# A change to a kernel

A Trainium2 kernel in raw Bass. Each change is traced through the code before it is run; then its result is given, and at the end why.

## The inputs

From the reference program:

~~~python
D_MODEL = 1024
BATCH = 1
SEQ = 256
DEPTH = 1
D_MIX = D_MODEL
CONV_CH = D_MIX // 2
CONV_WIDTH = 31
FOX_HEADS = 8
FOX_HEAD_DIM = 64
FOX_WIDTH = FOX_HEADS * FOX_HEAD_DIM
Q_BLOCK = 128
N_MEM = 256
MEM_HEADS = 4
MEM_HEAD_DIM = 128
MEM_INNER = MEM_HEADS * MEM_HEAD_DIM
D_FF = 4 * D_MODEL
EPS = 1e-6
NEG_INF = -1e30
IN_COLS = 2 * CONV_CH + 3 * FOX_WIDTH + FOX_HEADS
N_META = 16
D_MIX_2 = 2 * D_MODEL
SSD_HEAD_DIM = 64
SSD_HEADS = 24
D_SSD = SSD_HEADS * SSD_HEAD_DIM
SSD_GROUPS = 4
SSD_STATE = 128
SSD_CONV = 4
SSD_CHUNK = 128
D_XBC = D_SSD + 2 * SSD_GROUPS * SSD_STATE
D_SC = D_MIX_2 - D_SSD
SC_CONV = 3
D_IN = D_SSD + D_XBC + SSD_HEADS + 3 * D_SC
PEER_HEADS = 8
PEER_KEYS = 128
PEER_EXPERTS = PEER_KEYS * PEER_KEYS
PEER_TOPK = 16
PEER_QDIM = 256
PEER_HALF = PEER_QDIM // 2
PEER_BLOCK = 512
_drawn_inputs = setup_inputs
def setup_inputs(seed=0):
    out = dict(first_inputs(seed))
    for name, value in second_inputs(seed + 1).items():
        if name != "x":
            out[name + "_2"] = value
    return out
def setup_inputs(seed=0):
    import zlib
    import numpy as np
    out = dict(_drawn_inputs(seed))
    spreads = {}
    factors = {'conv_ln_b': 3.039, 'conv_ssd_b_2': 4.47, 'd_skip_2': 4.028, 'g_ffn_2': 3.04}
    for name, (base, spread) in spreads.items():
        noise = np.random.default_rng([zlib.crc32(name.encode()), seed]).standard_normal(out[name].shape)
        drawn = base * np.exp(spread * noise) if base else spread * noise
        out[name] = __import__('jax').numpy.asarray(drawn.astype(out[name].dtype))
    for name, factor in factors.items():
        out[name] = (out[name] * factor).astype(out[name].dtype)
    return out
~~~

## The kernel

This version passes the check below. Parts that the changes do not touch are left out, as marked.

~~~python
from contextlib import ExitStack
import numpy as np
import concourse.bass as bass
from concourse import mybir
P = 128
F32 = mybir.dt.float32
F32R = mybir.dt.float32r
U32 = mybir.dt.uint32
BF16 = mybir.dt.bfloat16
ACT = mybir.ActivationFunctionType
ALU = mybir.AluOpType
AX_X = mybir.AxisListType.X
D = 1024
KT = D // P
T = 256
TT = T // P
EPS = 1e-6
NEG = -1e30
SLOTS = 4
BLK = 1024
# ... lines 21 to 24 left out
FF_CHUNKS = 4 * D // P
META = 16
# ... lines 27 to 34 left out
PEER_H, TOPK, KEYS = 8, 16, 128
HK = PEER_H * TOPK
HALF = KEYS // 2
# ... lines 38 to 40 left out
STREAM = {}
N_BLOCKS = 0
for _name, _n in (("ag", 8), ("qk", 8), ("v", 4), ("mk", 4), ("mv", 4), ("wout", 8), ("mq", 4), ("mo", 4),
                  ("mlp", 2 * FF_CHUNKS), ("xbc", XBC_T), ("sc", 3 * SC_T), ("z", 12), ("wout2", 16),
                  ("wq", 16), ("peer", 2 * KEYS)):
    STREAM[_name] = N_BLOCKS
    N_BLOCKS += _n
GAINS = 6
COL = {}
N_COLS = 0
# ... lines 51 to 55 left out
N_ROWS = 0
# ... lines 57 to 66 left out
class Steps:
    def __init__(self, eng, sem):
        self.eng, self.sem, self.n = eng, sem, 0
    def __call__(self, ins):
        ins.then_inc(self.sem, 1)
        self.n += 1
        return self.n
    def wait(self, n=None):
        self.eng.wait_ge(self.sem, self.n if n is None else n)
def build(nc, stream, gain_cols, cols, rows, post_gains, x, mem, meta, keys_in, out, h2_spill):
    ctx = ExitStack()
    with ctx:
# ... lines 79 to 82 left out
        def sem(name):
            return ctx.enter_context(nc.semaphore(name))
        raw = sb("raw", [P, SLOTS, BLK])
        wh = sb("wh", [P, SLOTS, BLK], F32R)
        wl = sb("wl", [P, SLOTS, BLK], F32R)
        x_at = (nc.sbuf_base + 31) // 32 * 32
        X = sb("X", [P, TT, D])
# ... lines 90 to 99 left out
        gain = sb("gain", [P, GAINS * KT])
# ... lines 101 to 110 left out
        colp = at("colp", [P, N_COLS], 0)
        rowp = at("rowp", [P, N_ROWS], 2304)
        rowg = at("rowg", [P, 3, D], 8768)
        mask = at("mask", [P, 2 * P], 21056)
        memx = at("memx", [P, TT, D], 22080)
# ... lines 116 to 139 left out
        metax = at("metax", [META, D], 124192)
        SCX = at("SCX", [P, 3 * SC_T, TM], 8768)
        SP = at("SP", [P, SC_T, 2 + TM], 21824)
# ... lines 143 to 162 left out
        hid = at("hid", [P, HALF, T], 0)
        gates = at("gates", [P, 2, WIN, T], 65536)
        keys = at("keys", [P, 16, KEYS], 122880)
        SCO = at("SCO", [P, TT, 16, KEYS], 73728)
# ... lines 167 to 179 left out
        hotA2 = at("hotA2", [P, KEYS, BATCH], 120832, BF16)
        hotB2 = at("hotB2", [P, 3, WIN, BATCH], 122880, BF16)
        peer_ah = at("peer_ah", [P, 2, T], 0, F32R, base=x_at)
        peer_al = at("peer_al", [P, 2, T], 2048, F32R, base=x_at)
        hotA = at("hotA", [P, KEYS, BATCH], 4096, BF16, base=x_at)
        numbers = at("numbers", [P, KEYS, BATCH], 6144, BF16, base=x_at)
        hotB = at("hotB", [P, 3, WIN, BATCH], 0, BF16, base=masks_at)
        fin_x = at("fin_x", [P, TT, D], 0)
        fin_g = at("fin_g", [P, D], 8192)
        fin_t = at("fin_t", [P, TT, D], 12288)
        fin_j = at("fin_j", [P, TT, D], 20480)
        Y = ps("Y", [P, TT, D])
        AO = ps("AO", [P, 2, 512])
        M = ps("M", [P, 2, 512])
        THIN = KT * (FOX_H + SSD_H)
        thin_h = at("thin_h", [P, THIN], 0, F32R, base=choice_at)
        thin_l = at("thin_l", [P, THIN], 4 * THIN, F32R, base=choice_at)
        landed = [sem(f"landed{s}") for s in range(SLOTS)]
# ... lines 198 to 204 stand in the diff
        vec_step, act_step, pool_step = sem("vec_step"), sem("act_step"), sem("pool_step")
        norm_ss, norm_rstd, norm_scaled = sem("norm_ss"), sem("norm_rstd"), sem("norm_scaled")
        norm_turned, norm_hi, norm_lo = sem("norm_turned"), sem("norm_hi"), sem("norm_lo")
        v_out, f_prod, mv_out = sem("v_out"), sem("f_prod"), sem("mv_out")
        gate_sig, conv_pad = sem("gate_sig"), sem("conv_pad")
        conv_step, conv_done = sem("conv_step"), sem("conv_done")
        f_z, f_ln, logf, dec_done = sem("f_z"), sem("f_ln"), sem("logf"), sem("dec_done")
        ln_sum, ln_xc, ln_sq, ln_y, ln_silu, ln_hi, ln_lo = (sem(n) for n in (
            "ln_sum", "ln_xc", "ln_sq", "ln_y", "ln_silu", "ln_hi", "ln_lo"))
        at_logit, at_max, at_neg, at_exp, at_inv, at_p = (sem(n) for n in (
            "at_logit", "at_max", "at_neg", "at_exp", "at_inv", "at_p"))
        at_turn, at_pt, at_pv, at_hi, at_lo = (sem(n) for n in ("at_turn", "at_pt", "at_pv", "at_hi", "at_lo"))
        post_ss, post_rstd, post_y, x_ready = sem("post_ss"), sem("post_rstd"), sem("post_y"), sem("x_ready")
        hid_prod, hid_hi, hid_lo = sem("hid_prod"), sem("hid_hi"), sem("hid_lo")
        xconv, xsilu, z_out = sem("xconv"), sem("xsilu"), sem("z_out")
        dt_prod, dt_z, dt_ln, dt_a = sem("dt_prod"), sem("dt_z"), sem("dt_ln"), sem("dt_a")
        sc_y, sc_hi, sc_lo = sem("sc_y"), sem("sc_hi"), sem("sc_lo")
        tr_in, tr_out = sem("tr_in"), sem("tr_out")
        cb_prod, cb_mask, ac_prod, ac_exp = sem("cb_prod"), sem("cb_mask"), sem("ac_prod"), sem("ac_exp")
        xdd_w, xdd_done, xdt_done, xd_done = sem("xdd_w"), sem("xdd_done"), sem("xdt_done"), sem("xd_done")
        st_prod, st_done = sem("st_prod"), sem("st_done")
        au_done, seg_prod, seg_exp, seg_m, y_prod = (sem(n) for n in (
            "au_done", "seg_prod", "seg_exp", "seg_m", "y_prod"))
        off_prod, off_done, y_add, y_gate = sem("off_prod"), sem("off_done"), sem("y_add"), sem("y_gate")
        grp_ss, grp_rstd, grp_y, y_turn, y_hi, y_lo = (sem(n) for n in (
            "grp_ss", "grp_rstd", "grp_y", "y_turn", "y_hi", "y_lo"))
        spilled, s_prod, s_out = sem("spilled"), sem("s_prod"), sem("s_out")
        top_sub, top_exp, top_nat, top_turn, top_T = (sem(n) for n in (
            "top_sub", "top_exp", "top_nat", "top_turn", "top_T"))
        numbered, hot_b, g_prod, g_out = sem("numbered"), sem("hot_b"), sem("g_prod"), sem("g_out")
        ln_var, ln_rstd, fin_rstd = sem("ln_var"), sem("ln_rstd"), sem("fin_rstd")
        fin_in, fin_ss, fin_y, stored = sem("fin_in"), sem("fin_ss"), sem("fin_y"), sem("stored")
        LAST = {k: STREAM[k] + n for k, n in (("qk", 8), ("ag", 8), ("v", 4), ("mk", 4), ("mv", 4), ("wout", 8),
                                              ("mq", 4), ("mo", 4), ("mlp", 2 * FF_CHUNKS), ("xbc", XBC_T),
                                              ("sc", 12), ("z", 12), ("wout2", 16), ("wq", 16),
                                              ("peer", 2 * KEYS))}
        A_BASE = {}
        n_a = 0
        for name, n in (("ag", 8), ("qk", 8), ("mk", 4), ("mq", 4), ("mlp", FF_CHUNKS), ("xbc", XBC_T),
                        ("sc", 12), ("wq", 16), ("peer", KEYS)):
# ... lines 245 to 248 left out
        P0 = STREAM["peer"]
        def down_block(b0, c, n):
            return b0 + 2 * c + 2 if c < n - 1 else b0 + 2 * n - 1
        def pieces(n):
            two = [(X[:, j, :], P, j * P) for j in range(TT)]
            if n == 1:
                return [(memx[:, j, :], P, j * P) for j in range(TT)], mh, ml
            if n == 0 or n in (2, 3, 5):
                return two, xh, xl
            return [(s, r, META + c) for s, r, c in two] + [(metax[:, :], META, 0)], xh, xl
        NORM_TILES = [2, 2, 2, 2, 3, 2]
        units = [("fox", h, j) for h in range(FOX_H) for j in range(TT)]
        fox_units = len(units)
        units += [("mem", h, j) for h in range(MEM_H) for j in range(TT)]
        def unit_keys(u):
            kind, _, j = units[u]
            return P * (j + 1) if kind == "fox" else T
        def unit_dest(u):
            kind, h, j = units[u]
            if kind == "fox":
                r = FOX_D * (h % 2)
                return slice(r, r + FOX_D), mixh[:, CT + h // 2, P * j:P * j + P], mixl[:, CT + h // 2, P * j:P * j + P]
            return slice(0, P), moh[:, h, P * j:P * j + P], mol[:, h, P * j:P * j + P]
# ... lines 272 to 294 stand in the diff
                act.wait_ge(landed[s], (i + b // SLOTS + 1) * 16)
                if not (type(i) is int and 4 * i + b < 4):
                    act.wait_ge(w_used, i * 4 + (b - 3))
                nc.scalar.copy(wh[:, s, :], raw[:, s, :]).then_inc(split_hi, 1)
            def split_ahead(b0, n):
                for j in range(n):
                    split(b0 + 4, j)
            def norm_scale(n, ready=None):
                tiles, _, _ = pieces(n)
                t0 = sum(NORM_TILES[:n])
                for k, (src, r, c) in enumerate(tiles):
                    if ready:
                        ready(k)
                    nc.scalar.activation(xn[0:r, k, :], src, ACT.Square,
                                         accum_out=stat[0:r, k:k + 1]).then_inc(norm_ss, 1)
                for k, (src, r, c) in enumerate(tiles):
                    act.wait_ge(norm_rstd, t0 + k + 1)
                    nc.scalar.activation(xn[0:r, k, :], src, ACT.Copy, scale=stat[0:r, 8 + k:9 + k])\
                        .then_inc(norm_scaled, 1)
            def norm_part(n, k, q):
                tiles, dh, _ = pieces(n)
                _, r, c = tiles[k]
                g = 2 * (sum(NORM_TILES[:n]) + k) + q
                act.wait_ge(norm_turned, g + 1)
                for i in range(4):
                    kt = 4 * q + i
                    ins = nc.scalar.activation(dh[:, kt, c:c + r], M[:, g % 2, P * i:P * i + r], ACT.Copy,
                                               scale=gain[:, n * KT + kt:n * KT + kt + 1])
                ins.then_inc(norm_hi, 1)
            def norm(n, ready=None):
                norm_scale(n, ready)
                for k in range(NORM_TILES[n]):
                    for q in range(2):
                        norm_part(n, k, q)
            def evac(name, j, dest, n=T, scale=1.0, i=0, func=ACT.Copy):
# ... lines 330 to 343 stand in the diff
                split(STREAM["ag"] + 4, j)
            step.eng.wait_ge(a_free, 8)
            nc.scalar.activation(AG[:, CT:, :], AG[:, CT:, :], ACT.Sigmoid).then_inc(gate_sig, 1)
            norm_scale(1, lambda k: act.wait_ge(mem_in, 16) if k == 0 else None)
            for j in range(8):
                evac("qk", j, QK[:, j, :], scale=FOX_D ** -0.5 if j < 4 else 1.0)
                split(STREAM["qk"] + 4, j)
                if 2 <= j < 6:
                    norm_part(1, (j - 2) // 2, j % 2)
            split_ahead(STREAM["v"], 4)
            act.wait_ge(w_used, LAST["v"])
# ... lines 355 to 363 left out
            act.wait_ge(w_used, LAST["mv"])
            nc.scalar.copy(MV[:, :, :], Y[:, 1, :].rearrange("p (j c) -> p j c", j=TT)).then_inc(mv_out, 1)
            def layer_norm(s):
# ... lines 367 to 373 left out
                if s == LN_AT[2]:
                    act.wait_ge(ln_y, 1)
                    for c in range(CT):
                        ins = nc.scalar.activation(SQ[:, c, :], CV[:, c, :], ACT.Silu,
                                                   bias=colp[:, COL["ln_b"] + c:COL["ln_b"] + c + 1],
                                                   scale=colp[:, COL["ln_g"] + c:COL["ln_g"] + c + 1])
# ... lines 380 to 415 left out
            act.wait_ge(w_used, LAST["wout"])
            post(0)
            norm(2, lambda k: act.wait_ge(x_ready, k + 1))
# ... lines 419 to 423 left out
            act.wait_ge(w_used, LAST["mo"])
            post(1)
            norm(3, lambda k: act.wait_ge(x_ready, 2 + k + 1))
            def mlp(name, n, hid, act_, ah, func, base):
                b0 = STREAM[name]
                def hidden(s, i):
                    b = b0 if type(i) is int and i + s == 0 else b0 + 2 * s - 1
                    act.wait_ge(w_used, i * 4 + (b + 1))
# ... lines 432 to 441 left out
                with act.Fori(1, n // 2 - 1) as i:
# ... lines 443 to 448 left out
                for s in range(2):
                    c = 2 * i + s
                    hidden(s, i)
                    if up_block(b0, c) + 4 < N_BLOCKS:
                        split(up_block(b0, c) + 4, 0)
                    high(s, i)
                    if b0 + 2 * c + 4 < N_BLOCKS:
                        split(b0 + 2 * c + 4, 0)
                if b0 + 2 * n - 1 + 4 < N_BLOCKS:
                    split(b0 + 2 * n - 1 + 4, 0)
            mlp("mlp", FF_CHUNKS, mlp_hid, mlp_act, mlp_ah, ACT.Copy, 0)
            post(2)
            def ready4(k):
                if k == TT:
                    act.wait_ge(meta_in, 16)
                else:
                    act.wait_ge(x_ready, 4 + k + 1)
            norm(4, ready4)
# ... lines 467 to 469 left out
            step(nc.scalar.activation(rowp[:, ROW["a_log"]:ROW["a_log"] + SSD_H],
                                      rowp[:, ROW["a_log"]:ROW["a_log"] + SSD_H], ACT.Exp))
# ... lines 472 to 477 left out
            with act.Fori(1, XBC_T // 4) as i:
# ... lines 479 to 486 left out
            with act.Fori(0, SC_T * 3 // 4) as i:
# ... lines 488 to 499 left out
            for j in range(12):
# ... lines 501 to 508 left out
                act.wait_ge(w_used, STREAM["z"] + 4 * g + 4)
# ... lines 510 to 538 left out
            norm(5, lambda k: act.wait_ge(x_ready, 6 + k + 1))
            with act.Fori(0, 4) as i:
# ... lines 541 to 547 left out
            def hidden(c, b, s, i=0):
                act.wait_ge(w_used, i * 4 + (b + 1))
                nc.scalar.activation(hid[:, c, :], AO[:, s % 2, 0:T], ACT.Gelu).then_inc(a_free, 1)
            at_chunk = 0
            for j, until in enumerate(EXP_AT + (HALF,)):
                with act.Fori(at_chunk // 4, until // 4) as i:
                    for s in range(4):
                        hidden(i * 4 + s, P0 + s, s, i)
                        split(P0 + 4, s, i)
# ... lines 557 to 569 left out
            with act.Fori(0, WIN // 2) as i:
                for s in range(2):
                    gates_out(0, 0, i * 2 + s, s)
            def high_part(n, s, slot):
                act.wait_ge(hid_prod, n + (FF_CHUNKS + 1))
                nc.scalar.copy(peer_ah[:, s, :], hid[:, slot, :]).then_inc(hid_hi, 1)
            def both(c, s, i, first):
                high_part(c, s, c)
                if not first:
                    split(P0 + HALF + 3 + 2 * s, 0, i)
                act.wait_ge(hid_lo, c + (FF_CHUNKS + 1))
                split(P0 + HALF + 4 + 2 * s, 0, i)
                nc.scalar.activation(hid[:, c, :], AO[:, s, 0:T], ACT.Gelu).then_inc(a_free, 1)
            for w in range(2):
# ... lines 584 to 588 left out
                with act.Fori(WIN // 2 * w + (w == 0), WIN // 2 * (w + 1)) as i:
# ... lines 590 to 592 left out
            def second(s, i, w):
                c = i * 4 + s
                if not (type(i) is int and c < 2):
                    act.wait_ge(w_used, c + (P0 + 3 * HALF - 1))
                high_part(c + HALF, s % 2, c)
                if not (type(i) is int and (c == 0 or c > HALF - 3)):
                    split(P0 + 3 * HALF + 2 + s, 0, i)
                if w == 2:
                    gates_out(3, 3 * WIN, c, s % 2)
            for i in (0, (1, WIN // 4), (WIN // 4, HALF // 4 - 1), HALF // 4 - 1):
                if type(i) is int:
                    for s in range(4):
                        second(s, i, 3 if i else 2)
                else:
# ... lines 607 to 616 stand in the diff
                                     accum_out=stat[:, 4 + j:5 + j]).then_inc(fin_ss, 1)
            for j in range(TT):
                act.wait_ge(fin_y, 2 + j + 1)
                act.dma_start(out[:, j, :], fin_x[:, j, :]).then_inc(stored, 16)
            act.wait_ge(stored, 32)
        @block.vector
        def _(dve):
            step = Steps(dve, vec_step)
            def split(b0, j, i=0):
                b = b0 + j
                dve.wait_ge(split_hi, i * 4 + (b + 1))
                s = b % SLOTS
                nc.vector.tensor_tensor(wl[:, s, :], raw[:, s, :], wh[:, s, :].bitcast(F32), ALU.subtract)\
                    .then_inc(split_lo, 1)
# ... lines 631 to 633 left out
            def norm_part(n, k, q):
                tiles, dh, dl = pieces(n)
                _, r, c = tiles[k]
                g = 2 * (sum(NORM_TILES[:n]) + k) + q
                dve.wait_ge(norm_hi, g + 1)
                for i in range(4):
                    kt = 4 * q + i
                    ins = nc.vector.scalar_tensor_tensor(
                        out=dl[:, kt, c:c + r], in0=M[:, g % 2, P * i:P * i + r],
                        scalar=gain[:, n * KT + kt:n * KT + kt + 1],
                        in1=dh[:, kt, c:c + r].bitcast(F32), op0=ALU.mult, op1=ALU.subtract)
                ins.then_inc(norm_lo, 1)
            def norm(n):
                for k in range(NORM_TILES[n]):
                    for q in range(2):
                        norm_part(n, k, q)
# ... lines 650 to 659 stand in the diff
            split_ahead(STREAM["ag"], 8)
            dve.wait_ge(gate_sig, 1)
            nc.vector.tensor_tensor(UP[:, :, CONV_W - 1:], AG[:, 0:CT, :], AG[:, CT:, :], ALU.mult)\
                .then_inc(conv_pad, 1)
            dve.wait_ge(conv_pad, 2)
            taps = [(w, c) for w in range(CONV_W) for c in range(CT)]
            def conv(k):
                w, c = taps[k]
                src = UP[:, c, w:w + T]
                if w == 0:
                    nc.vector.tensor_scalar(CV[:, c, :], src, col("conv_w", c * CONV_W), col("conv_b", c),
# ... lines 671 to 676 left out
            done = [0]
            def some_taps(n):
                for k in range(done[0], min(done[0] + n, len(taps))):
                    conv(k)
                done[0] = min(done[0] + n, len(taps))
            for j in range(8):
                split(STREAM["qk"] + 4, j)
                some_taps(3 if 2 <= j < 6 else 5)
                if 2 <= j < 6:
                    norm_part(1, (j - 2) // 2, j % 2)
            for j in range(4):
# ... lines 688 to 694 stand in the diff
            step(nc.vector.tensor_tensor(zf, M[:, 0, 0:16].rearrange("p (j h) -> p j h", j=TT),
                                         bf[:, None, :].to_broadcast([P, TT, FOX_H]), ALU.add))
            step.wait()
            nc.vector.scalar_tensor_tensor(out=z8, in0=zf, scalar=-1.0, in1=zf, op0=ALU.mult, op1=ALU.min)\
                .then_inc(f_z, 1)
            nc.vector.tensor_scalar(zf, zf, 0.0, None, ALU.min).then_inc(f_z, 1)
            some_taps(6)
            dve.wait_ge(f_ln, 1)
            nc.vector.tensor_tensor(zf, zf, z8, ALU.subtract).then_inc(logf, 1)
            for j in range(4):
# ... lines 705 to 736 left out
            def attention(first, last, between=None):
                for s in range(first, last + 4):
# ... lines 739 to 762 left out
                        dve.wait_ge(at_exp, u + 1)
                        nc.vector.reciprocal(stat[:, 22 + u % 2:23 + u % 2], stat[:, 20 + u % 2:21 + u % 2])\
                            .then_inc(at_inv, 1)
                        dve.wait_ge(at_inv, u + 1)
                        nk = unit_keys(u)
                        nc.vector.tensor_scalar(att_p[:, u % 2, 0:nk], att_p[:, u % 2, 0:nk],
                                                stat[:, 22 + u % 2:23 + u % 2], None, ALU.mult).then_inc(at_p, 1)
                    u = s - 3
                    if first <= u < last:
                        rows_, dh, dl = unit_dest(u)
                        dve.wait_ge(at_hi, u + 1)
# ... lines 774 to 779 stand in the diff
                                                   in1=rowg[:, p, :], op0=ALU.mult, op1=ALU.mult)\
                        .then_inc(post_y, 1)
                    dve.wait_ge(post_y, 2 * p + j + 1)
                    nc.vector.tensor_tensor(X[:, j, :], X[:, j, :], xn[:, j, :], ALU.add).then_inc(x_ready, 1)
            attention(0, fox_units, layer_norm)
            split_ahead(STREAM["wout"], 8)
            post(0)
            norm(2)
            split_ahead(STREAM["mq"], 4)
            attention(fox_units, len(units))
            split_ahead(STREAM["mo"], 4)
            post(1)
            norm(3)
# ... lines 793 to 797 left out
            def mlp(name, n, hid, act_, ah, al, func, free_base, base):
# ... lines 799 to 802 left out
                def low(s, i):
                    dve.wait_ge(hid_hi, i * 2 + (base + s + 1))
                    nc.vector.tensor_tensor(al[:, s, :], act_[:, s, :], ah[:, s, :].bitcast(F32), ALU.subtract)\
                        .then_inc(hid_lo, 1)
# ... lines 807 to 812 left out
                with dve.Fori(1, n // 2 - 1) as i:
# ... lines 814 to 818 left out
                for s in range(2):
# ... lines 820 to 822 left out
                    if up_block(b0, c) + 4 < N_BLOCKS:
                        split(up_block(b0, c) + 4, 0)
                    low(s, i)
                    if down_block(b0, c - 1, n) + 4 < N_BLOCKS:
                        split(down_block(b0, c - 1, n) + 4, 0)
                if down_block(b0, n - 1, n) + 4 < N_BLOCKS:
                    split(down_block(b0, n - 1, n) + 4, 0)
            mlp("mlp", FF_CHUNKS, mlp_hid, mlp_act, mlp_ah, mlp_al, squared_relu, A_BASE["mlp"], 0)
            post(2)
            norm(4)
            step(nc.vector.memset(XB[:, :, 0:3], 0.0))
            dve.wait_ge(dt_prod, 1)
            db = rowp[:, ROW["dt_bias"]:ROW["dt_bias"] + SSD_H]
            ea = rowp[:, ROW["a_log"]:ROW["a_log"] + SSD_H]
# ... lines 837 to 858 left out
            def conv4(i):
                for w in range(4):
                    for j in range(4):
# ... lines 862 to 864 left out
                        wt = colp[:, bass.ds(i * 16 + (o + 4 * j + w), 1)]
                        if w == 0:
                            bias = colp[:, bass.ds(i * 4 + (COL["ssd_b"] + j), 1)]
# ... lines 868 to 872 left out
            with dve.Fori(0, XBC_T // 4) as i:
# ... lines 874 to 877 left out
            with dve.Fori(0, SC_T * 3 // 4) as i:
# ... lines 879 to 898 left out
            def group_norm(c):
                dve.wait_ge(grp_rstd, c + 1)
                for g in range(SSD_G):
                    nc.vector.scalar_tensor_tensor(
                        out=YO[c][:, GW * g:GW * g + GW], in0=YO[c][:, GW * g:GW * g + GW],
                        scalar=stat[:, 28 + g:29 + g],
                        in1=rowp[:, ROW["ssd_norm"] + GW * g:ROW["ssd_norm"] + GW * g + GW],
# ... lines 906 to 957 left out
            for j in range(TT):
                dve.wait_ge(w_used, LAST["wout2"])
                nc.vector.tensor_tensor(X[:, j, :], X[:, j, :], Y[:, j, :], ALU.add).then_inc(x_ready, 1)
            norm(5)
            with dve.Fori(0, 4) as i:
# ... lines 963 to 965 left out
            def turn(ins):
                step(ins)
                turns[0] += 1
                if turns[0] % 6 == 0 and turns[1] < HALF:
                    split(P0 + 4, turns[1])
                    turns[1] += 1
            def splits_until(n):
                while turns[1] < n:
                    split(P0 + 4, turns[1])
# ... lines 975 to 1032 left out
            splits_until(HALF)
# ... lines 1034 to 1043 left out
            def hot(window, base, c, s, A, B, read=True):
# ... lines 1045 to 1050 left out
                nc.vector.tensor_tensor(A[:, :, :], numbers[:, :, :],
                                        i2T[:, t][:, None, :].to_broadcast([P, KEYS, BATCH]), ALU.is_equal)\
# ... lines 1053 to 1060 left out
            with dve.Fori(1, WIN // 2) as i:
# ... lines 1062 to 1067 left out
            def low_part(n, s, slot):
                dve.wait_ge(hid_hi, n + (FF_CHUNKS + 1))
                nc.vector.tensor_tensor(peer_al[:, s, :], hid[:, slot, :], peer_ah[:, s, :].bitcast(F32),
                                        ALU.subtract).then_inc(hid_lo, 1)
# ... lines 1072 to 1074 left out
            def both(c, s, i, w, first):
# ... lines 1076 to 1078 left out
                if not first:
                    split(P0 + HALF + 3 + 2 * s, 0, i)
                split(P0 + HALF + 4 + 2 * s, 0, i)
            dve.wait_ge(g_out, WIN)
            for w in range(2):
# ... lines 1084 to 1088 left out
                with dve.Fori(WIN // 2 * w + (w == 0), WIN // 2 * (w + 1)) as i:
                    for s in range(2):
                        both(i * 2 + s, s, i, w, False)
            def second(s, i, w):
# ... lines 1093 to 1096 left out
                if not (type(i) is int and (c < 2 or c == HALF - 1)):
                    split(P0 + 3 * HALF + 1 + s, 0, i)
                low_part(c + HALF, s % 2, c)
            for i in (0, (1, WIN // 4), (WIN // 4, HALF // 4 - 1), HALF // 4 - 1):
                if type(i) is int:
                    if i == 0:
                        dve.wait_ge(g_out, 3 * WIN)
                    for s in range(4):
                        second(s, i, 3 if i else 2)
                else:
                    if i[0] > 1:
                        dve.wait_ge(g_out, 4 * WIN)
# ... lines 1109 to 1117 stand in the diff
                nc.vector.scalar_tensor_tensor(out=fin_x[:, j, :], in0=fin_t[:, j, :], scalar=stat[:, 12 + j:13 + j],
                                               in1=fin_g[:, :], op0=ALU.mult, op1=ALU.mult).then_inc(fin_y, 1)
        @block.gpsimd
        def _(pool):
            step = Steps(pool, pool_step)
            nc.gpsimd.memset(ones[:, :], 1.0).then_inc(consts, 1)
            nc.gpsimd.memset(ident[:, :], 0.0).then_inc(consts, 1)
            nc.gpsimd.memset(mask[:, :], 0.0).then_inc(consts, 1)
            nc.gpsimd.memset(neg_half[:, :], -0.5).then_inc(consts, 1)
            nc.gpsimd.iota(ranks[:, :], [[1, TOPK]], base=0, channel_multiplier=0,
# ... lines 1128 to 1142 left out
            def norm(n):
                tiles, _, _ = pieces(n)
                t0 = sum(NORM_TILES[:n])
                for k, (_, r, _) in enumerate(tiles):
                    pool.wait_ge(norm_ss, t0 + k + 1)
                    inverse_root(stat[0:r, 8 + k:9 + k], stat[0:r, k:k + 1], D, norm_rstd)
# ... lines 1149 to 1152 left out
            norm(0)
            norm(1)
# ... lines 1155 to 1160 left out
            for p in range(3):
                post(p)
                norm(2 + p)
# ... lines 1164 to 1167 left out
            for k in range(SC_T):
                t0, t1 = sct[:, k % 2, :], SP_tmp[:, :]
                def tap(w):
                    return SP[:, k, META + w:META + w + T], colp[:, COL["sc_w"] + 3 * k + w:COL["sc_w"] + 3 * k + w + 1]
# ... lines 1172 to 1206 left out
            def skip(c):
                nc.gpsimd.tensor_tensor(XT[:, c + 1, :].rearrange("p (h d) -> p h d", h=SSD_H),
                                        XT[:, c + 1, :].rearrange("p (h d) -> p h d", h=SSD_H),
                                        bc(rowp[:, ROW["d_skip"]:ROW["d_skip"] + SSD_H], P), ALU.mult)\
# ... lines 1211 to 1235 left out
            pool.wait_ge(w_used, LAST["wout2"])
            pool.dma_start(keys[:, :, :], keys_in).then_inc(keys_land, 16)
            pool.wait_ge(x_ready, 8)
            pool.dma_start(h2_spill, X[:, :, :]).then_inc(spilled, 16)
            norm(5)
            pool.wait_ge(spilled, 16)
            pool.wait_ge(norm_scaled, sum(NORM_TILES))
            nc.gpsimd.iota(numbers[:, :, :], [[1, KEYS], [0, BATCH]], base=0, channel_multiplier=0,
# ... lines 1244 to 1248 left out
        def _(pe):
            def mm(o, a, b, start, stop):
                return nc.tensor.matmul(o, a, b, start=start, stop=stop)
            def wide(name, j, rh, rl, n, i=0):
                b = STREAM[name] + j
                e = A_BASE[name] + j
                s = b % SLOTS
                pe.wait_ge(split_lo, i * 4 + (b + 1))
                if not (type(i) is int and 4 * i + e < 2):
                    pe.wait_ge(a_free, i * 4 + (e - 1))
                wide_products(s, e % 2, rh, rl, n).then_inc(w_used, 1)
            def wide_products(s, bank, rh, rl, n):
                for kt in range(KT):
                    h, l = wh[:, s, P * kt:P * kt + P], wl[:, s, P * kt:P * kt + P]
                    mm(AO[:, bank, 0:n], h, rh[:, kt, 0:n], kt == 0, False)
                    mm(AO[:, bank, 0:n], h, rl[:, kt, 0:n], False, False)
# ... lines 1265 to 1271 stand in the diff
                        ins = mm(outs[j][n], al[j], wh[:, s, o:o + 512], False, last)
                return ins
            Y4 = [[Y[:, j, 0:512], Y[:, j, 512:1024]] for j in range(TT)]
            def flat_stage(name, n, ah, al):
                for kt in range(n):
                    b = STREAM[name] + kt
                    pe.wait_ge(split_lo, b + 1)
                    flat(b % SLOTS, Y4, [ah[:, kt, P * j:P * j + P] for j in range(TT)],
                         [al[:, kt, P * j:P * j + P] for j in range(TT)], (0, 512), kt == 0, kt == n - 1)\
                        .then_inc(w_used, 1)
            def half_stage(b0, half, ah, al, c0, between=None):
                for k in range(4):
                    pe.wait_ge(split_lo, b0 + k + 1)
                    for q in range(2):
                        kt = 2 * k + q
                        ins = flat((b0 + k) % SLOTS, [[Y4[half][j]] for j in range(TT)],
# ... lines 1288 to 1290 left out
                    ins.then_inc(w_used, 1)
                    if between:
                        between(k)
            def norm_part(n, k, q):
                _, r, _ = pieces(n)[0][k]
                t = sum(NORM_TILES[:n]) + k
                pe.wait_ge(norm_scaled, t + 1)
                g = 2 * t + q
                if g >= 2:
                    pe.wait_ge(norm_lo, g - 1)
                for i in range(4):
                    kt = 4 * q + i
                    ins = nc.tensor.transpose(M[:, g % 2, P * i:P * i + r], xn[0:r, k, P * kt:P * kt + P],
                                              ident[0:r, 0:r])
                ins.then_inc(norm_turned, 1)
            def norm(n):
                for k in range(NORM_TILES[n]):
                    for q in range(2):
                        norm_part(n, k, q)
                pe.wait_ge(norm_lo, 2 * sum(NORM_TILES[:n + 1]))
            def thin(outs, at, width):
                for o, r, c in outs:
# ... lines 1313 to 1318 left out
            norm(0)
            for j in range(8):
                wide("ag", j, xh, xl, T)
            for j in range(8):
                wide("qk", j, xh, xl, T)
                if 2 <= j < 6:
                    norm_part(1, (j - 2) // 2, j % 2)
# ... lines 1326 to 1397 left out
            norm(2)
# ... lines 1399 to 1404 left out
            norm(3)
            def mlp(name, n, ah, al, base):
                b0 = STREAM[name]
                def up(s, i, bank):
                    b = b0 + 2 * s - 1
                    pe.wait_ge(split_lo, i * 4 + (b + 1))
                    pe.wait_ge(a_free, i * 2 + (A_BASE[name] + s - 1))
                    wide_products(b % SLOTS, bank, xh, xl, T).then_inc(w_used, 1)
                def down(b, s, i, first, last):
                    pe.wait_ge(split_lo, i * 4 + (b + 1))
                    pe.wait_ge(hid_lo, i * 2 + (base + s + 1))
                    flat(b % SLOTS, Y4, [ah[:, s, P * j:P * j + P] for j in range(TT)],
                         [al[:, s, P * j:P * j + P] for j in range(TT)], (0, 512), first, last).then_inc(w_used, 1)
                pe.wait_ge(split_lo, b0 + 1)
                wide_products(b0 % SLOTS, A_BASE[name] % 2, xh, xl, T).then_inc(w_used, 1)
                for s in range(2):
                    up(s + 1, 0, (s + 1) % 2)
                    down(b0 + 2 + 2 * s, s, 0, s == 0, False)
                with pe.Fori(1, n // 2 - 1) as i:
                    for s in range(2):
                        up(s + 1, i, (s + 1) % 2)
                        down(b0 + 2 + 2 * s, s, i, False, False)
                i = n // 2 - 1
                up(1, i, 1)
                down(b0 + 2, 0, i, False, False)
                down(down_block(b0, n - 1, n) - 4 * i, 1, i, False, True)
            mlp("mlp", FF_CHUNKS, mlp_ah, mlp_al, 0)
            norm(4)
# ... lines 1433 to 1435 left out
            with pe.Fori(0, XBC_T // 4) as i:
                for j in range(4):
                    wide("xbc", j, xh, xl, TM, i)
            with pe.Fori(0, SC_T * 3 // 4) as i:
# ... lines 1440 to 1533 left out
            for j in range(16):
# ... lines 1535 to 1538 left out
                pe.wait_ge(split_lo, b + 1)
                flat(b % SLOTS, Y4, [m2h[:, kt, P * c:P * c + P] for c in range(TT)],
                     [m2l[:, kt, P * c:P * c + P] for c in range(TT)], (0, 512), j == 0, j == 15).then_inc(w_used, 1)
# ... lines 1542 to 1544 left out
            norm(5)
            with pe.Fori(0, 4) as i:
# ... lines 1547 to 1559 left out
            def up(s, b, bank, e, i=0):
                pe.wait_ge(split_lo, i * 4 + (b + 1))
                wide_products(b % SLOTS, bank, xh, xl, T).then_inc(w_used, 1)
            with pe.Fori(0, HALF // 4) as i:
                for s in range(4):
                    pe.wait_ge(a_free, i * 4 + (A_BASE["peer"] + s - 1))
                    up(s, P0 + s, s % 2, 0, i)
# ... lines 1567 to 1581 left out
            with pe.Fori(1, WIN // 2) as i:
# ... lines 1583 to 1585 left out
            def down(n, b, s, i, first, last):
                pe.wait_ge(split_lo, i * 4 + (b + 1))
                pe.wait_ge(hid_lo, n + (FF_CHUNKS + 1))
                flat(b % SLOTS, Y4, [peer_ah[:, s, P * j:P * j + P] for j in range(TT)],
                     [peer_al[:, s, P * j:P * j + P] for j in range(TT)], (0, 512), first, last).then_inc(w_used, 1)
# ... lines 1591 to 1593 left out
            def both(c, s, i, w, first):
                pe.wait_ge(a_free, c + (A_BASE["peer"] + HALF - 1))
                up(s, P0 + HALF + 2 * s, s, 0, i)
                next_gates(w + 1, c + (-WIN * w), s)
                down(c, P0 + HALF + 1 + 2 * s, s, i, first, False)
            for w in range(2):
                if w == 0:
                    both(0, 0, 0, 0, True)
                    both(1, 1, 0, 0, False)
                with pe.Fori(WIN // 2 * w + (w == 0), WIN // 2 * (w + 1)) as i:
                    for s in range(2):
                        both(i * 2 + s, s, i, w, False)
            for w in range(2, 4):
                with pe.Fori(8 * w - 16, 8 * w - 8 - (w == 3)) as i:
                    for s in range(4):
# ... lines 1609 to 1616 stand in the diff
    a = {k: np.asarray(v) for k, v in inputs.items()}
    def wide_blocks(w):
        return w.reshape(KT, P, -1, P).transpose(2, 1, 0, 3).reshape(-1, P, BLK)
    def flat_blocks(w):
        return w.reshape(-1, P, BLK)
    def half_blocks(w):
        return w.reshape(4, 2, P, 512).transpose(0, 2, 1, 3).reshape(-1, P, BLK)
    def mlp_blocks(up, down):
        u, d = wide_blocks(up), flat_blocks(down)
        n = len(u)
# ... lines 1627 to 1630 left out
    def peer_blocks(up, down):
        u, d = wide_blocks(up), flat_blocks(down)
        pairs = np.stack([u[HALF:], d[:HALF]], 1).reshape(-1, P, BLK)
        return np.concatenate([u[:HALF], pairs, d[HALF:]])
# ... lines 1635 to 1637 left out
    stream = np.concatenate([
# ... lines 1639 to 1644 left out
    assert stream.shape == (N_BLOCKS, P, BLK)
# ... lines 1646 to 1648 left out
    gain_cols = np.concatenate([on_partitions(a[k], KT) for k in (
        "norm_mix_pre", "norm_memkv", "norm_mem_pre", "norm_mlp_pre", "g_mix_2", "g_ffn_2")], 1)
    cols = np.concatenate([
# ... lines 1652 to 1656 left out
    rows = np.concatenate([a[k].reshape(-1) for k in ("b_forget", "dt_bias_2", "a_log_2", "d_skip_2", "ssd_norm_w_2")])
    post = np.stack([a[k].reshape(-1) for k in ("norm_mix_post", "norm_mem_post", "norm_mlp_post", "g_final_2")])
    keys_in = a["sub_keys_2"][0].reshape(16, KEYS, P).transpose(2, 0, 1)
    arrays = {
        "in_stream": stream, "in_gains": gain_cols, "in_cols": cols, "in_rows": rows, "in_post": post,
        "in_x": a["x"][0].reshape(TT, P, D).transpose(1, 0, 2), "in_mem": a["mem"][0].reshape(TT, P, D).transpose(1, 0, 2),
# ... lines 1663 to 1668 left out
    spill = nc.dram_tensor("h2_spill", (P, TT, D), F32).ap()
# ... lines 1670 to 1674 left out
~~~

## The check

Each version is built for the chip and then run in the instruction-level simulator with its race detector on. The run must end, and the outputs must be finite and agree with the reference within bounds. A version can fail by a data race, a semaphore race, a deadlock, NaN or inf, wrong values, a read of memory that it has not written, or a refusal by the build. The simulator fills memory that was never written with NaN and refuses most reads of bytes that still belong to an earlier tile. The race detector takes semaphore waits and drains, with what follows from them, as order. Queue order serves between TensorE's matmuls and transposes, except in the row-tile case below; on another engine it does not order a compute instruction's write after an earlier compute instruction's read, whatever the distance. It also counts as data races, when nothing orders them, two engines on one PSUM bank and 32-partition quadrant, reads included; two matmuls from different row tiles of one tiling mode into one bank and quadrant; and two Pool instructions in which different Q7 cores both read or both write the same 16 partitions, the cores being counted from each operand's start partition. A wait on an engine's compute instruction covers its earlier compute instructions. Most reads of SBUF or PSUM bytes last written under another tensor's name are refused, padding included.

## Change 1, to the kernel above

~~~diff
--- before.py
+++ after.py
@@ -198,7 +198,8 @@
         split_hi, split_lo = sem("split_hi"), sem("split_lo")
         w_used = sem("w_used")
         a_free = sem("a_free")
-        x_in, mem_in, par_in, row_in = sem("x_in"), sem("mem_in"), sem("par_in"), sem("row_in")
+        x_in, mem_in, par_in, row_in = [sem(f"x_in{j}") for j in range(TT)], sem("mem_in"), sem("par_in"), sem("row_in")
+        gain_in, rowg_in, y_half = sem("gain_in"), sem("rowg_in"), sem("y_half")
         meta_in, keys_land = sem("meta_in"), sem("keys_land")
         consts = sem("consts")
         thin_hi, thin_lo = sem("thin_hi"), sem("thin_lo")
@@ -272,23 +273,35 @@
         block = ctx.enter_context(nc.Block())
         @block.sync
         def _(sp):
-            sp.dma_start(X[:, :, :], x).then_inc(x_in, 16)
+            sp.dma_start(X[:, 0, :], x[:, 0, :]).then_inc(x_in[0], 16)
+            sp.dma_start(X[:, 1, :], x[:, 1, :]).then_inc(x_in[1], 16)
             for s in range(SLOTS):
                 sp.dma_start(raw[:, s, :], stream[s]).then_inc(landed[s], 16)
-            with sp.Fori(1, N_BLOCKS // SLOTS) as i:
+            sp.dma_start(colp[:, :], cols).then_inc(par_in, 16)
+            def first_blocks(b0):
+                for s in range(SLOTS):
+                    sp.wait_ge(split_lo, b0 + s - 3)
+                    sp.dma_start(raw[:, s, :], stream[b0 + s]).then_inc(landed[s], 16)
+            first_blocks(SLOTS)
+            sp.dma_start(memx[:, :, :], mem).then_inc(mem_in, 16)
+            first_blocks(2 * SLOTS)
+            sp.dma_start(rowp[:, :], rows.partition_broadcast(P)).then_inc(row_in, 16)
+            for n in range(3):
+                first_blocks((3 + n) * SLOTS)
+                sp.dma_start(rowg[:, n, :], post_gains[n].partition_broadcast(P)).then_inc(rowg_in, 16)
+            sp.dma_start(metax[:, :], meta).then_inc(meta_in, 16)
+            with sp.Fori(6, N_BLOCKS // SLOTS) as i:
                 for s in range(SLOTS):
                     sp.wait_ge(split_lo, i * SLOTS + s - 3)
                     sp.dma_start(raw[:, s, :], stream[i * SLOTS + s]).then_inc(landed[s], 16)
+            sp.wait_ge(spilled, 16)
+            sp.wait_ge(hid_lo, FF_CHUNKS + HALF + 28)
+            sp.dma_start(fin_x[:, :, :], h2_spill).then_inc(fin_in, 16)
+            sp.dma_start(fin_g[:, :], post_gains[3].partition_broadcast(P)).then_inc(fin_in, 16)
         @block.scalar
         def _(act):
             step = Steps(act, act_step)
-            act.dma_start(gain[:, :], gain_cols).then_inc(par_in, 16)
-            act.dma_start(colp[:, :], cols).then_inc(par_in, 16)
-            act.dma_start(rowp[:, :], rows.partition_broadcast(P)).then_inc(row_in, 16)
-            act.dma_start(memx[:, :, :], mem).then_inc(mem_in, 16)
-            for n in range(3):
-                act.dma_start(rowg[:, n, :], post_gains[n].partition_broadcast(P)).then_inc(row_in, 16)
-            act.dma_start(metax[:, :], meta).then_inc(meta_in, 16)
+            act.dma_start(gain[:, :], gain_cols).then_inc(gain_in, 16)
             def split(b0, j, i=0):
                 b = b0 + j
                 s = b % SLOTS
@@ -330,14 +343,15 @@
                 e = A_BASE[name] + j
                 act.wait_ge(w_used, i * 4 + (STREAM[name] + j + 1))
                 nc.scalar.activation(dest, AO[:, e % 2, 0:n], func, scale=scale).then_inc(a_free, 1)
-            norm_scale(0, lambda k: act.wait_ge(x_in, 16) if k == 0 else None)
-            for j in range(SLOTS):
-                split(0, j)
-                if j == 1:
-                    act.wait_ge(par_in, 32)
-                    norm_part(0, 0, 0)
+            norm_scale(0, lambda k: act.wait_ge(x_in[k], 16))
+            act.wait_ge(gain_in, 16)
+            norm_part(0, 0, 0)
+            split(0, 0)
             for k, q in ((0, 1), (1, 0), (1, 1)):
                 norm_part(0, k, q)
+            for j in range(1, SLOTS):
+                split(0, j)
+            act.wait_ge(par_in, 16)
             nc.scalar.copy(thin_h[:, :], colp[:, COL["w_f"]:COL["w_f"] + THIN]).then_inc(thin_hi, 1)
             for j in range(8):
                 evac("ag", j, AG[:, j, :])
@@ -607,10 +621,6 @@
                     with act.Fori(*i) as k:
                         for s in range(4):
                             second(s, k, 2 if i[0] == 1 else 3)
-            act.wait_ge(w_used, N_BLOCKS)
-            act.wait_ge(spilled, 16)
-            act.dma_start(fin_x[:, :, :], h2_spill).then_inc(fin_in, 16)
-            act.dma_start(fin_g[:, :], post_gains[3].partition_broadcast(P)).then_inc(fin_in, 16)
             for j in range(TT):
                 act.wait_ge(fin_y, j + 1)
                 nc.scalar.activation(fin_j[:, j, :], fin_t[:, j, :], ACT.Square,
@@ -650,10 +660,14 @@
             def col(name, k):
                 return colp[:, COL[name] + k:COL[name] + k + 1]
             nc.vector.memset(UP[:, :, 0:CONV_W - 1], 0.0).then_inc(conv_pad, 1)
-            for j in range(SLOTS):
+            dve.wait_ge(gain_in, 16)
+            norm_part(0, 0, 0)
+            split(0, 0)
+            for k, q in ((0, 1), (1, 0), (1, 1)):
+                norm_part(0, k, q)
+            for j in range(1, SLOTS):
                 split(0, j)
-            dve.wait_ge(par_in, 32)
-            norm(0)
+            dve.wait_ge(par_in, 16)
             dve.wait_ge(thin_hi, 1)
             nc.vector.tensor_tensor(thin_l[:, :], colp[:, COL["w_f"]:COL["w_f"] + THIN], thin_h[:, :].bitcast(F32),
                                     ALU.subtract).then_inc(thin_lo, 1)
@@ -688,7 +702,7 @@
                 split(STREAM["v"] + 4, j)
                 some_taps(6)
             dve.wait_ge(f_prod, 1)
-            dve.wait_ge(row_in, 64)
+            dve.wait_ge(row_in, 16)
             z8 = stat[:, 32:48].rearrange("p (j h) -> p j h", j=TT)
             zf = SQ[:, 0, 0:16].rearrange("p (j h) -> p j h", j=TT)
             bf = rowp[:, ROW["b_forget"]:ROW["b_forget"] + FOX_H]
@@ -774,6 +788,8 @@
                         nc.vector.tensor_tensor(dl[rows_, :], Y[rows_, 1, 512 * (u % 2):512 * (u % 2) + P],
                                                 dh[rows_, :].bitcast(F32), ALU.subtract).then_inc(at_lo, 1)
             def post(p):
+                if p == 0:
+                    dve.wait_ge(rowg_in, 48)
                 for j in range(TT):
                     dve.wait_ge(post_rstd, 2 * p + j + 1)
                     nc.vector.scalar_tensor_tensor(out=xn[:, j, :], in0=Y[:, j, :], scalar=stat[:, 12 + j:13 + j],
@@ -1109,9 +1125,9 @@
                     with dve.Fori(*i) as k:
                         for s in range(4):
                             second(s, k, 2 if i[0] == 1 else 3)
-            dve.wait_ge(w_used, N_BLOCKS)
             dve.wait_ge(fin_in, 32)
             for j in range(TT):
+                dve.wait_ge(y_half, j + 1)
                 nc.vector.tensor_tensor(fin_t[:, j, :], fin_x[:, j, :], Y[:, j, :], ALU.add).then_inc(fin_y, 1)
             for j in range(TT):
                 dve.wait_ge(fin_rstd, j + 1)
@@ -1265,7 +1281,7 @@
                     ins = mm(AO[:, bank, 0:n], l, rh[:, kt, 0:n], False, kt == KT - 1)
                 return ins
             def flat(s, outs, ah, al, offs, first, last):
-                for j in range(TT):
+                for j in range(len(outs)):
                     for n, o in enumerate(offs):
                         mm(outs[j][n], ah[j], wh[:, s, o:o + 512], first, False)
                         mm(outs[j][n], ah[j], wl[:, s, o:o + 512], False, False)
@@ -1609,8 +1625,16 @@
                         if w == 2:
                             next_gates(3, i * 4 + s, s % 2)
                         down(i * 4 + (HALF + s), P0 + 3 * HALF + s, s % 2, i, False, False)
-            for s in range(4):
-                down(KEYS - 4 + s, P0 + 3 * HALF + s, s % 2, HALF // 4 - 1, False, s == 3)
+            for s in range(2):
+                down(KEYS - 4 + s, P0 + 3 * HALF + s, s, HALF // 4 - 1, False, False)
+            for j in range(TT):
+                for s in range(2):
+                    b = N_BLOCKS - 2 + s
+                    pe.wait_ge(split_lo, b + 1)
+                    pe.wait_ge(hid_lo, KEYS - 1 + s + FF_CHUNKS)
+                    ins = flat(b % SLOTS, [Y4[j]], [peer_ah[:, s, P * j:P * j + P]],
+                               [peer_al[:, s, P * j:P * j + P]], (0, 512), False, s == 1)
+                ins.then_inc(y_half, 1)
 def kernel(**inputs):
     import concourse.bacc as _bacc
     from concourse.bass_utils import run_bass_kernel_spmd as _run
~~~

### Trace

1. The diff, hunk by hunk.
   - Semaphores: `x_in` becomes a list of two; `gain_in`, `rowg_in` and `y_half` are new.
   - `sync`: X loads in two halves. `colp`, `memx`, `rowp`, three `rowg` rows and `metax` move here between explicit rounds of raw loads. `Fori` starts at 6. The `fin_x` and `fin_g` loads move here behind `spilled` and `hid_lo`.
   - `scalar`: only `gain` is still loaded there. Norm 0 parts and splits 0 to 3 are reordered. The tail loads and `wait_ge(w_used, N_BLOCKS)` go.
   - `vector`: the matching reorder; `par_in` 16, `row_in` 16, `rowg_in` 48 in `post(0)`; the `w_used` wait becomes `y_half`.
   - `tensor`: `flat` loops over `len(outs)`; the last two blocks run one Y half at a time.

2. Raw ring. Round 0 loads blocks 0 to 3. `first_blocks(4)` waits `split_lo` 1, 2, 3, 4, and block 4 goes into slot 0 once block 0 has been split low. The calls use b0 = 4, 8, 12, 16, 20, so blocks 4 to 23 are loaded; `Fori(6, ...)` starts at block 24 with wait 24-3 = 21. Nothing is skipped or doubled, and `landed[s]` gains 16 per round, as `(i + b // SLOTS + 1) * 16` expects. The scalar read of raw precedes `split_hi`, which the vector engine awaits before `split_lo`, so both readers are covered.

3. Can the reordered start deadlock? Scalar: part (0,0,0), split 0, parts (0,1), (1,0), (1,1), splits 1 to 3. Vector has the same order. TensorE turns g=0 and g=1 with no `norm_lo` wait; g=2 needs `norm_lo` 1 from (0,0,0), and g=3 needs 2 from (0,0,1). Vector reaches (0,0,1) after split 0, which needs `split_hi` 1, and scalar gives that after part (0,0,0) and once `landed[0]` reaches 16. At the end `norm_lo` is 4, which releases `wide("ag", 0)`. `split_hi` still counts blocks 0, 1, 2, 3. No cycle forms.

4. Initial operands. Square on `X[:, k, :]` waits for `x_in[k]`, and the first loop has awaited both before the Copy passes. `gain` is read by scalar and vector in norm 0, each behind its own `gain_in` 16. `colp` is issued right after the four first blocks with no wait, and scalar and vector both await `par_in` 16 before `thin_h` and `thin_l`. Later `colp` readers follow those two waits.

5. Could a moved load arrive too late, or wait on its own consumer? `memx` is issued after `split_lo` 4; scalar asks for `mem_in` after the `ag` stage, where blocks 4 to 11 are already split. `rowp` is issued after `split_lo` 8, and vector asks in the v stage. The third `rowg` row follows block 23, behind `split_lo` 20. `post(0)` comes after the splits of `wout` (blocks 28 to 35), and blocks 24 and up are issued only after that row. `metax` precedes the `Fori`, and scalar awaits `meta_in` in norm 4. No consumer stands ahead of the splits that release its load.

6. Do those later loads overwrite something? Each was loaded at the kernel's start before and kept until the same read, so a tile sharing its bytes in between would have destroyed it in the earlier version too. `memx` spans 22080 to 30272, right after `mask` (21056 to 22080); `rowg` spans 8768 to 21056. The ranges touch without overlapping. `SCX` at 8768 comes after `post(2)`.

7. Semaphore values. `rowg_in` has three DMAs in flight and a single wait at 48, the full sum. `fin_in` is awaited at 32, two full DMAs. The DMA page of the Trainium skill warns that a partial value proves nothing while several DMAs share a semaphore; no partial value is used here.

8. Early `fin_x` load, the boldest move. A hid slot is 256*4 = 1024 bytes. `fin_x` covers slots 0 to 7, `fin_g` 8 to 11, `fin_t` 12 to 19, `fin_j` 20 to 27. The wait is `FF_CHUNKS + HALF + 28`. `down` awaits `n + FF_CHUNKS + 1` for part n, so this value means n = HALF+27, slot 27 of the second half, has been read by vector. Scalar's read of the slot gave the `hid_hi` that vector awaited, and the producer gave `hid_prod` before that. Slots 0 to 27 are therefore dead. Are `fin_t` and `fin_j` ordered without the old `w_used` wait? Vector writes `fin_t` behind `fin_in` 32, which follows the sync engine's `hid_lo` wait, and scalar writes `fin_j` behind `fin_y`. The chain holds for vector's own earlier reads as well. `spilled` 16 covers the DRAM source.

9. TensorE tail. Before: n = 124..127, blocks P0+252..255. Now `down(KEYS-4+s, P0+3*HALF+s, s, 15)` gives blocks P0+252 and 253, parts 124 and 125. Then b = N_BLOCKS-2+s = P0+254+s, and the `hid_lo` wait KEYS-1+s+FF_CHUNKS equals n+FF_CHUNKS+1 for n = 126+s. Slot s matches n's parity. Each j adds both blocks to its two banks, `stop` at s=1; no product is lost or doubled.

10. The last two blocks no longer raise `w_used`, so it ends at N_BLOCKS-2. Who needs more? Scalar's `second` at c=63 awaits 63+P0+191 = P0+254 = N_BLOCKS-2, just reached. The last split awaits N_BLOCKS-4. The two N_BLOCKS waits that are printed are removed. Waits in left-out lines, Pool's among them, are not visible.

11. PSUM. `Y[:, j, :]` is 4096 bytes, two banks per j. `y_half` 1 is on the last j=0 matmul; vector then reads banks of j=0 while TensorE writes those of j=1. The PSUM page counts collisions per bank and quadrant, and these banks differ. For j=1 vector awaits 2. TensorE completes matmuls in program order, so one increment covers all earlier ones.

12. `flat` with `len(outs)`: `Y4` has two entries and `half_stage` builds a list over `range(TT)`, so the printed callers still run two. The new call passes one-entry lists for outs, ah and al. The SP queue can issue the plain and broadcast loads, and SBUF gains nothing.

13. Weighing: no step leaves a fault. The riskiest access is the `fin_x` load over hid while the peer loop still runs, closed by `sp.wait_ge(hid_lo, FF_CHUNKS + HALF + 28)`; next is the read of Y's first half, closed by `y_half` on separate banks. What remains are waits in left-out lines. The forecast is a pass.

Verdict before the run: it passes the check (chance of passing: 87 in 100).

### Result

The version passed the check. It also gave the right result on a Trainium2 chip.

## Why change 1 passed

A near version failed with a data race:

~~~text
RaceCondition: Single-core race (core 0)
WRITE(raw) without proper synchronization with prior op READ(raw) which is DVE instruction #88, but this WRITE is only synchronized with DVE instructions through #82. The current op is SDMA packets on HWDGE queue of SP (qSPDynamicHW) engines 0,1,2,3,4,5,6,7,8,9,10,11,12,13,14,15 (#33 on engine 0).
Prior Instruction I-2255 : DVE TensorTensor wait:S[split_hi]>=21 out=[dt.float32r@wl_set:[[4096, 128], [1, 1024]]] in=[dt.float32@raw_set:[[4096, 128], [1, 1024]], dt.float32@wh_set:[[4096, 128], [1, 1024]]] op=AluOpType.subtract  update:S[split_lo]++1
[cut]
~~~

From that version to this one (the hunks that bear on the fault; 3 others are left out):

~~~diff
--- before.py
+++ after.py
@@ -291,8 +291,12 @@
                 sp.dma_start(rowg[:, n, :], post_gains[n].partition_broadcast(P)).then_inc(rowg_in, 16)
             sp.dma_start(metax[:, :], meta).then_inc(meta_in, 16)
-            with sp.Fori(1, N_BLOCKS // SLOTS) as i:
+            with sp.Fori(6, N_BLOCKS // SLOTS) as i:
                 for s in range(SLOTS):
                     sp.wait_ge(split_lo, i * SLOTS + s - 3)
                     sp.dma_start(raw[:, s, :], stream[i * SLOTS + s]).then_inc(landed[s], 16)
+            sp.wait_ge(spilled, 16)
+            sp.wait_ge(hid_lo, FF_CHUNKS + HALF + 28)
+            sp.dma_start(fin_x[:, :, :], h2_spill).then_inc(fin_in, 16)
+            sp.dma_start(fin_g[:, :], post_gains[3].partition_broadcast(P)).then_inc(fin_in, 16)
         @block.scalar
         def _(act):
~~~

The easiest break was the join between the explicit raw loads and the loop. `first_blocks` runs with b0 = 4, 8, 12, 16, 20 and loads blocks 4 to 23, ending on `split_lo` 20. `sp.Fori(6, N_BLOCKS // SLOTS)` then starts at block 24 with wait 6*4+0-3 = 21, which counts the low split of block 20, the last reader of slot 0.

The near version kept `sp.Fori(1, ...)`. Its first wait is 1*4+0-3 = 1, long since met, so the DMA rewrites slot 0 while block 20 may still be unread. The message names that pair: a DVE subtract waiting `split_hi`>=21, which is b+1 for b = 20, reading raw (I-2255, DVE #88), against a write from the SP queue ordered only with DVE through #82. That #82 is block 19's split, reached by the wait on 20, is likely. The restarted loop would also load blocks 4 to 23 again; the wrong data that follows is not run.

The deciding rule comes from the code and the message: a slot's reload needs a wait that counts the last read of that slot.

The early `fin_x` load over `hid` is held by `sp.wait_ge(hid_lo, FF_CHUNKS + HALF + 28)`: slots 0 to 27 are read by then, and the four final tiles cover exactly those.

The trace in hindsight. The forecast was right. Step 2 decided it: rounds to block 23, the loop from block 24, first wait 21, the very place where the near version raced. Steps 8 to 11 recount correctly: slots 0 to 27 cover 28672 bytes, part 126+s waits KEYS-1+s+FF_CHUNKS, and `w_used` ends at N_BLOCKS-2, just what `second` asks at c = 63. Step 10 left Pool's unseen waits open, and step 12 covered only the printed callers of `flat`; the passing run settles both for the simulator, and the chip run gave the right result.

To carry over. When the first rounds of a ring-buffer loop are unrolled by hand, recount the loop's start index: its first block and first wait must continue from the last hand-written round, since a stale, already-met wait lets a DMA overwrite a slot still being read.
